# A change to a kernel

A Trainium2 kernel in raw Bass. Each change is traced through the code before it is run; then its result is given, and at the end why.

## The inputs

From the reference program:

~~~python
D_MODEL = 2048
BATCH = 1
SEQ = 256
DEPTH = 1
CHUNK = 64
N_META = 16
Q_BLOCK = 128
EPS = 1e-6
D_SSM = D_MODEL // 2
SSM_GROUP = 16
N_SSM_GROUPS = D_SSM // SSM_GROUP
SSM_STATE = 64
DT_MIN = 1e-3
DT_MAX = 1e-1
MLA_HEADS = 8
QK_NOPE = 128
QK_ROPE = 64
V_HEAD = 128
Q_LORA = 512
KV_LORA = 256
D_ATTN = MLA_HEADS * V_HEAD
ROPE_BASE = 10000.0
D_MIX = D_SSM + D_ATTN
D_IN = D_SSM + Q_LORA + KV_LORA + QK_ROPE
D_FF = 5504
CONV_W = 3
_first_inputs = first_inputs
_narrow_inputs = first_inputs
DEPTH_2 = 2
HEAD_DIM = 128
N_MIXERS = 4
HEADS_PER_MIXER = D_MODEL // HEAD_DIM // N_MIXERS
GROUP_WIDTH = HEADS_PER_MIXER * HEAD_DIM
MIX_WIDTH = N_MIXERS * GROUP_WIDTH
ROPE_THETA = 500000.0
ROPE_FRACTION = 4
NSA_KV_WIDTH = HEAD_DIM
NSA_CMP_BLOCK = 32
NSA_CMP_STRIDE = 16
NSA_CMP_HIDDEN = 256
NSA_SLC_BLOCK = 64
NSA_TOPK = 16
NSA_LOCAL_BLOCKS = 2
NSA_WINDOW = 512
DIFF_QK_DIM = HEAD_DIM // 2
D_FF_2 = 5632
CONV_WIDTH = 3
NEG_INF = -1e30
FORCE_SCORE = 1e9
def setup_inputs(seed=0):
    out = dict(first_inputs(seed))
    for name, value in second_inputs(seed + 1).items():
        if name != "x":
            out[name + "_2"] = value
    return out
def setup_inputs(seed=0):
    import zlib
    import numpy as np
    out = dict(_drawn_inputs(seed))
    spreads = {}
    factors = {'lam_re': 3.229,
     'norm_mix_pre_2': 8.0,
     'norm_mix_post_2': 8.0,
     'norm_mlp_pre_2': 8.0,
     'norm_mlp_post_2': 8.0,
     'nsa_pe_k_2': 8.0,
     'nsa_pe_v_2': 8.0,
     'nsa_cmp_k1_2': 8.0,
     'nsa_cmp_k2_2': 8.0,
     'nsa_cmp_v1_2': 8.0,
     'nsa_cmp_v2_2': 7.11,
     'fox_forget_bias_2': 8.0,
     'diff_lambda_2': 8.0,
     'diff_norm_2': 64.0,
     'mlp_conv_b_2': 28.234}
    for name, (base, spread) in spreads.items():
        noise = np.random.default_rng([zlib.crc32(name.encode()), seed]).standard_normal(out[name].shape)
        drawn = base * np.exp(spread * noise) if base else spread * noise
        out[name] = jnp.asarray(drawn.astype(out[name].dtype))
    for name, factor in factors.items():
        out[name] = (out[name] * factor).astype(out[name].dtype)
    return out
~~~

## The kernel

This version passes the check below. Parts that the changes do not touch are left out, as marked.

~~~python
import math
from contextlib import ExitStack
import concourse.bass as bass
import numpy as np
from concourse import mybir
F32 = mybir.dt.float32
F32R = mybir.dt.float32r
ALU = mybir.AluOpType
ACT = mybir.ActivationFunctionType
P = 128
D = 2048
DC = D // P
TILE = 2048
RAW = 4
EPS = 1e-6
NEG = -1e30
META, SEQ = 16, 256
T1 = META + SEQ
# ... lines 19 to 31 left out
T2 = SEQ
# ... lines 33 to 36 left out
SCALE_DIFF = 64 ** -0.5
# ... lines 38 to 47 left out
        at = [slots + h for h in range(halves)]
# ... lines 49 to 84 left out
    at = 0
# ... lines 86 to 96 left out
    for name, count, each in (("in", 15, 1), ("sums", 1, 1), ("q_b", 1, 4), ("sums", 1, 1), ("q_b", 2, 4), ("k_b", 1, 8), ("rstd_t", 1, 1),
                              ("rope", 1, 5), ("v_b", 1, 6)):
# ... lines 99 to 104 left out
TK = T1 - META + 2
def back_plan():
    plan, uses, banks = [], {}, 0
    for kind, count, each in (("glu", TILES1["glu"], 2), ("w_out", TILES1["w_out"], 2)):
# ... lines 109 to 112 left out
    at = 0
# ... lines 114 to 125 left out
FIRST2 = (0, NM2)
# ... lines 127 to 137 left out
V2 = {}
# ... lines 139 to 142 left out
    V2[_name] = _at
    _at += _n
NV2 = _at
C1 = dict(ident=0, ones=128, shift=256, rot=640, cos=768, sin=768 + T1, mask0=768 + 2 * T1, mask1=848 + 2 * T1,
          zero=1056 + 2 * T1)
NC1 = 1056 + 3 * T1
C2 = {}
_at = 0
for _name, _n in (("ident", 128), ("ones", 128), ("rot_h", 128), ("rot_d", 128), ("cos_h", 256), ("sin_h", 256),
                  ("cos_d", 256), ("sin_d", 256), ("causal", 256), ("tri_ge", 128), ("tri_le", 256),
                  ("past", 384), ("past_neg", 384), ("cmp", 32), ("cmp01", 2 * 16)):
# ... lines 154 to 159 stand in the diff
    return math.ldexp(math.floor(m * 2 ** bits) / 2 ** bits, e)
PI1 = _low_bits_off(TWO_PI, 11)
# ... lines 162 to 173 left out
    def at(self, name, shape, offset, dtype=F32):
        self.serial += 1
        return self.nc.alloc_sbuf_tensor_at(f"{name}_{self.serial}", shape, dtype, offset=self.base + offset)
R_RAW = 0
R_WHI = R_RAW + RAW * TILE * 4
R_X = R_WHI + RAW * TILE * 4
CH = T1 * 4
R_XN = R_X + 16 * CH
R_F = R_XN + 32 * CH
R_Y = R_F + 32 * CH
R_C = R_Y + 16 * CH
R_C_SIZE = NC2 * 4 + 64
R_V = R_C + (R_C_SIZE + 31) // 32 * 32
R_S = R_V + (max(NV1, NV2) * 4 + 31) // 32 * 32
R_END = 212864
def build(nc, ins, outs, dbg=None, upto=None):
    ctx = ExitStack()
    with ctx:
        b = Builder(nc, ctx)
        assert R_S + 24000 < R_END, (R_S, R_END)
        sem = lambda n: ctx.enter_context(nc.semaphore(n))
# ... lines 195 to 203 left out
        eps = b.at("eps", [P, 1], R_END - 64)
        unused = b.at("unused", [P, 1], R_END - 32)
        G = [ctx.enter_context(nc.psum_tensor(f"gemm{s}", [P, 512], F32)) for s in range(RAW)]
        A = [ctx.enter_context(nc.psum_tensor(f"att{s}", [P, 512], F32)) for s in range(4)]
        stream = ins["stream"]
        class Phase:
# ... lines 210 to 216 left out
            def sem(self, name):
                s = nc.alloc_semaphore(f"{self.name}_{name}")
                self.sems.append(s)
                return s
# ... lines 221 to 228 left out
        def clear_old(sp):
            for s in b.old_sems:
                sp.sem_clear(s)
# ... lines 232 to 243 stand in the diff
        sq0 = b.at("sq0", [P, 8, T1], R_Y + 8 * CH)
        qah = b.at("qa_hi", [P, 4, T1], R_XN, F32R)
        qal = b.at("qa_lo", [P, 4, T1], R_XN + 4 * CH, F32R)
        kvh = b.at("kv_hi", [P, 2, T1], R_XN + 8 * CH, F32R)
        kvl = b.at("kv_lo", [P, 2, T1], R_XN + 10 * CH, F32R)
        qn = b.at("q_nope", [P, 8, T1], R_XN + 12 * CH)
        qp = b.at("q_pe", [P, 4, T1], R_XN + 20 * CH)
# ... lines 251 to 325 left out
        with Phase("front") as ph:
# ... lines 327 to 339 left out
            (scored, masked, maxed, expd, inv, diag, p_turned, copied, valued, taken, reloaded) = (ph.sem(k) for k in (
                "scored", "masked", "maxed", "expd", "inv", "diag", "p_turned", "copied", "valued", "taken", "reloaded"))
            x_in = [ph.sem(f"x_in{k}") for k in range(4)]
            slot = lambda n: n % RAW
            bank = lambda use: G[use % 4]
            gain = lambda name, c: v1[:, V1[name] + c:V1[name] + c + 1]
            ident = lambda k: cst("ident", 128)[0:k, 0:k]
# ... lines 347 to 349 left out
            def _(sp):
                clear_old(sp)
                def load(n):
                    if n >= RAW:
                        sp.wait_ge(w_used, n - (RAW - 1))
                    wide = TILE if n < NB else PLAN1[n - NB][2]
                    sp.dma_start(raw[:, slot(n), 0:wide], ins["stream"][n][:, 0:wide]).then_inc(w_loaded[slot(n)], 16)
                def load_x(k):
                    sp.dma_start(xT[:, 4 * k:4 * k + 4, :], ins["hT"][:, 4 * k * T1:(4 * k + 4) * T1].rearrange(
                        "p (c t) -> p c t", c=4)).then_inc(x_in[k], 16)
# ... lines 360 to 366 stand in the diff
                load_x(2)
                load_x(3)
                load(2)
                sp.dma_start(braw[:, :, :, :], ins["s5"][:, 96:96 + 1024].rearrange("p (a q c) -> p a q c", a=2, c=16)).then_inc(s5_rest, 16)
                sp.dma_start(craw[:, :, :, :], ins["s5"][:, 1120:1120 + 1024].rearrange("p (a q c) -> p a q c", a=2, c=16)).then_inc(s5_rest, 16)
# ... lines 372 to 378 stand in the diff
                sp.wait_ge(bparted, 8)
                sp.wait_ge(parts, 8)
                sp.dma_start(xT[:, :, :], ins["hT"].rearrange("p (c t) -> p c t", c=DC)).then_inc(reloaded, 16)
                sp.wait_ge(reloaded, 16)
            @ph.block.gpsimd
            def _(pool):
# ... lines 385 to 387 left out
                for k in range(8):
                    pool.wait_ge(x_squared, 2 * k + 2)
# ... lines 390 to 459 left out
            def _(pe):
# ... lines 461 to 544 left out
                def side(n):
# ... lines 546 to 553 left out
                    else:
                        if 0 <= c - 2 < 8:
                            turn_y(c - 2)
                        if 0 <= c < 8:
                            taps(c)
# ... lines 559 to 565 stand in the diff
                    pe.wait_ge(x_low, c + 1)
# ... lines 567 to 646 left out
                def scores(u):
# ... lines 648 to 655 left out
                    pe.matmul(A[u % 2][0:nq, 0:nk], qp[rows, h // 2, q0:q0 + nq], kr[rows, 0:nk], start=False, stop=True,
                              skip_group_check=True).then_inc(scored, 1)
# ... lines 658 to 693 left out
            def _(act):
                def hi(n):
                    act.wait_ge(w_loaded[slot(n)], 16 * (n // RAW + 1))
                    if n >= RAW:
                        act.wait_ge(w_used, n - (RAW - 1))
                    wide = TILE if n < NB else PLAN1[n - NB][2]
                    act.copy(whi[:, slot(n), 0:wide], raw[:, slot(n), 0:wide]).then_inc(w_hi, 1)
                def root(std, bank_, dim):
                    act.activation(std, bank_[:, 0:T1], ACT.Sqrt, bias=eps[:, 0:1], scale=1.0 / dim).then_inc(rooted, 1)
# ... lines 703 to 752 left out
                def latent(c):
                    act.activation(qah[:, c, :] if c < 4 else kvh[:, c - 4, :], lat[:, 1 + c, :], ACT.Copy,
                                   scale=gain("q_a", c) if c < 4 else gain("kv_a", c - 4)).then_inc(l_high, 1)
# ... lines 756 to 828 left out
            def _(dve):
                count = [0]
# ... lines 831 to 964 left out
                def invert(std, k):
                    dve.wait_ge(rooted, k)
                    return dve.reciprocal(std, std).then_inc(inverted, 1)
# ... lines 968 to 1054 left out
                def weigh(u):
# ... lines 1056 to 1058 left out
                    dve.reciprocal(r, st[0:nq, 2, u % 4:u % 4 + 1]).then_inc(inv, 1)
# ... lines 1060 to 1062 left out
                    dve.tensor_scalar(dg[0:nq, u % 2, 0:nq], cst("ident", nq)[0:nq], r, None, ALU.mult).then_inc(diag, 1)
                def out(u):
# ... lines 1065 to 1069 left out
                    dve.tensor_copy(u1[:, 8 + h, q0:q0 + nq], G[u % 2][:, 0:nq]).then_inc(taken, 1)
                for s in range(U + 4):
# ... lines 1072 to 1075 left out
                    if s >= 4:
                        out(s - 4)
# ... lines 1078 to 1083 stand in the diff
        fp1 = b.at("f_pair1", [P, 2, DC, T2], R_F, F32R)
        gate = b.at("gate", [P, 4, TK], R_S)
        sq1 = b.at("sq1", [P, 4, TK], R_S + 4 * CH)
        by_rms = b.at("by_rms", [P, 4, TK], R_S + 8 * CH)
        rstd_s = b.at("rstd_ssm", [P, TK], R_S + 12 * CH)
        rstd_a = b.at("rstd_attn", [P, TK], R_S + 13 * CH)
# ... lines 1090 to 1095 left out
        sq_sum1 = b.at("squares1", [P, T2], R_S + 25 * CH)
        y2 = b.at("y2", [P, DC, T2], R_Y)
        U1 = UB + USES1
        F1 = sum(PASSES1)
        up_at1 = [sum(PASSES1[:p]) for p in range(len(PASSES1))]
        pass_of1 = lambda j: max(p for p in range(len(PASSES1)) if up_at1[p] <= j)
        keep = slice(T1 - TK, T1)
        tail = slice(META, T1)
        last = len(PASSES1) - 1
# ... lines 1105 to 1115 stand in the diff
            gain = lambda name, c: v1[:, V1[name] + c:V1[name] + c + 1]
            @ph.block.sync
# ... lines 1118 to 1123 stand in the diff
                        sp.dma_start(v2[:, :], ins["vec2"][0]).then_inc(v_loaded, 16)
                    sp.wait_ge(w_used, n - (RAW - 1))
# ... lines 1126 to 1131 stand in the diff
                    pool.wait_ge(bank_free, UB + USE1["dn", DC * last + c] + 1)
                    pool.memset(xT[:, c, tail], 0.0)
            @ph.block.tensor
            def _(pe):
# ... lines 1136 to 1202 left out
                for n in range(NB + 20, N1):
# ... lines 1204 to 1223 left out
                    if c == 0:
                        for i in range(2):
                            pe.wait_ge(w_lo, n + i + 1)
                            pe.wait_ge(bank_free, UB + use + i - 3)
                            for j in range(np_ - 1):
                                if i == 0:
                                    pe.wait_ge(f_low, up_at1[p] + j + 1)
                                pair_step(use + i, n + i, j, j, np_, fp1, every)
                        pe.wait_ge(f_low, up_at1[p] + np_)
                        for i in range(2):
                            pair_step(use + i, n + i, np_ - 1, np_ - 1, np_, fp1, every).then_inc(w_used, 1)
                    elif c >= 2:
# ... lines 1236 to 1238 left out
                            m = pair_step(use, n, j, j, np_, fp1, every)
# ... lines 1240 to 1249 stand in the diff
                    act.wait_ge(w_loaded[slot(n)], 16 * (n // RAW + 1))
                    act.wait_ge(w_used, n - (RAW - 1))
                    act.copy(whi[:, slot(n), 0:wide_of(n)], raw[:, slot(n), 0:wide_of(n)]).then_inc(w_hi, 1)
                def root(std, bank_, after, count, dim):
                    act.wait_ge(after, count)
                    act.activation(std, bank_[:, 0:TK], ACT.Sqrt, bias=eps[:, 0:1], scale=1.0 / dim).then_inc(rooted, 1)
                def sig(c):
                    if c >= 4:
                        act.wait_ge(z_done, c - 3)
                    act.activation(gate[:, c % 4, :], bank(USE1["glu", c // 2] + c % 2)[:, 0:TK], ACT.Sigmoid,
                                   bias=gain("b_glu", c)).then_inc(gated, 1)
                def ssm_out(c):
                    act.wait_ge(z_done, c + 1)
                    act.activation(op1[:, 0, c, :], u1[:, c, keep], ACT.Copy, scale=gain("ssm", c)).then_inc(s_high, 1)
# ... lines 1264 to 1267 left out
                    act.activation(sq1[:, c % 4, :], u1[:, c, keep], ACT.Square).then_inc(squared, 1)
# ... lines 1269 to 1307 left out
                for n in range(NB + 20, N1):
# ... lines 1309 to 1311 left out
                    if kind == "up":
# ... lines 1313 to 1322 left out
                        else:
# ... lines 1324 to 1326 left out
                            act.activation(cg1[:, j % 2, :], ug[:, j % 2, TK - T2:TK], ACT.Identity, bias=gain("conv_b", j),
                                           scale=gain("conv2", j)).then_inc(ident, 1)
# ... lines 1329 to 1337 left out
            def _(dve):
# ... lines 1339 to 1350 left out
                def invert(std, count):
                    dve.wait_ge(rooted, count)
                    dve.reciprocal(std, std).then_inc(inverted, 1)
# ... lines 1354 to 1399 left out
                for n in range(NB + 20, N1):
                    kind, k, wide = PLAN1[n - NB]
                    use = USE1[kind, k]
                    if kind == "up":
# ... lines 1404 to 1420 left out
                        else:
# ... lines 1422 to 1431 left out
                            dve.wait_ge(ident, j + 1)
# ... lines 1433 to 1435 left out
                            dve.scalar_tensor_tensor(out=dst, in0=u[:, 0:T2], scalar=gain("conv0", j), in1=dst,
                                                     op0=ALU.mult, op1=ALU.add).then_inc(conv, 1)
                        continue
                    p, c = divmod(k, DC)
# ... lines 1440 to 1445 stand in the diff
                    dve.tensor_tensor(y, y, bank(use)[:, T2:2 * T2], ALU.add).then_inc(bank_free, 1)
                    if p == last and 2 <= c < DC - 1:
                        if c >= 3:
# ... lines 1449 to 1455 stand in the diff
        xp2 = b.at("x_pair2", [P, 2, DC, T2], R_XN, F32R)
        fp2 = b.at("f_pair2", [P, 2, DC, T2], R_F, F32R)
        xh2, xl2, fh2, fl2 = xp2[:, 0, :, :], xp2[:, 1, :, :], fp2[:, 0, :, :], fp2[:, 1, :, :]
# ... lines 1459 to 1465 stand in the diff
        tok = b.at("token_rows", [P, 2, TOKW], R_Y + 10240)
# ... lines 1467 to 1495 left out
        st = b.at("stats2", [P, 4, 4], R_XT)
        gates = b.at("gates", [P, 2, 12], R_XT + 64)
        flog = b.at("log_forget", [P, 4, 8], R_XT + 192)
# ... lines 1499 to 1507 stand in the diff
        cv = b.at("conv2", [P, 2, T2], R_S + 12288)
        ac = b.at("acted2", [P, 2, T2], R_S + 14336)
        hid = b.at("hidden2", [P, 2, T2], R_S + 16384)
        kcmp = b.at("k_cmp", [P, CMPW], R_XT + 384)
        vcmp = b.at("v_cmp", [CMPW, 128], R_XT + 448)
# ... lines 1513 to 1555 left out
        def layer(l):
# ... lines 1557 to 1577 left out
            with Phase(f"layer{l}") as ph:
                (swapped, by_cos, by_sin, added, padded, summed, high, low, gated, fx, fe, fl_, lm, hidden, hidden_t,
                 hidden_hi, hidden_lo, scored, masked, expd, inv, diag, turned, copied, valued, taken_hi, taken, squared,
# ... lines 1581 to 1595 stand in the diff
                gain = lambda name, c: v2[:, V2[name] + c:V2[name] + c + 1]
                up_at = [sum(PASSES2[:p]) for p in range(len(PASSES2))]
                pass_of = lambda j: max(p for p in range(len(PASSES2)) if up_at[p] <= j)
                F2 = sum(PASSES2)
# ... lines 1600 to 1607 stand in the diff
                            sp.dma_start(v2[:, :], ins["vec2"][l + 1]).then_inc(v_loaded, 16)
                        wide = wide_of(n)
                        sp.wait_ge(w_used, n0 + n - (RAW - 1))
                        sp.dma_start(raw[:, slot(n), 0:wide], stream[n0 + n][:, 0:wide]).then_inc(w_loaded[slot(n)], 16)
                    b.issued = min(n0 + N2 + RAW, n_all)
                    sp.wait_ge(v_loaded, 16)
                @ph.block.gpsimd
                def _(pool):
                    def join(e):
                        for c in range(DC):
                            pool.wait_ge(scaled, DC * e + c + 1)
                            pool.tensor_tensor(X(c), X(c), scaled_y[:, c % 4, :], ALU.add).then_inc(joined, 1)
                    join(0)
                    pool.memset(kvc[:, :, T2:T1], 0.0)
                    pool.memset(tbh[:, :, 512:BW].bitcast(F32), 0.0)
                    pool.memset(tbl[:, :, 512:BW].bitcast(F32), 0.0)
                    pool.memset(hidh[:, :, :].bitcast(F32), 0.0)
                    pool.memset(hidl[:, :, :].bitcast(F32), 0.0).then_inc(padded, 1)
                    for c in range(14):
                        pool.wait_ge(bank_free, u0 + rope_after[c] + 1)
                        if c >= 2:
                            pool.wait_ge(added, c - 1)
                        pool.tensor_tensor(rope_a[:, c % 2, :], rope_in[c], cst(rope_of(c)[1], T2), ALU.mult).then_inc(by_cos, 1)
                    join(1)
                @ph.block.tensor
# ... lines 1633 to 1642 stand in the diff
                        return pe.matmul(bank(use)[:, 0:T2], wlo[:, slot(n), k * P:k * P + P], pairs[:, 0, c, :], start=False,
                                         stop=(k == nk - 1), skip_group_check=True)
# ... lines 1645 to 1652 stand in the diff
                        for c in range(DC):
                            pe.wait_ge(x_low, DC * e + c + 1)
# ... lines 1655 to 1667 left out
                    def turn_rstd():
                        pe.wait_ge(inverted, 2)
# ... lines 1670 to 1712 left out
                    def stick(q):
# ... lines 1714 to 1730 left out
                        if 2 <= q < 6:
# ... lines 1732 to 1735 left out
                            pe.matmul(A[3][:, 0:256], v4b[:, 0, h * P:(h + 1) * P], zmask[:, h % 2, 0:256], start=True, stop=False,
                                      skip_group_check=True)
                            pe.matmul(A[3][:, 128:256], v4b[:, 1, h * P:(h + 1) * P], zmask[:, h % 2, 256:STICK], start=False, stop=True,
                                      skip_group_check=True).then_inc(z_value, 1)
# ... lines 1740 to 1772 left out
                    for n, (kind, k, wide, mid, end) in enumerate(PLAN2):
# ... lines 1774 to 1867 left out
                        elif kind == "dn":
                            p, c = divmod(k, DC)
                            np_ = PASSES2[p]
                            if c == 0:
                                for i in range(2):
                                    pe.wait_ge(w_lo, n0 + n + i + 1)
                                    pe.wait_ge(bank_free, u0 + use + i - 3)
                                    for j in range(np_ - 1):
                                        if i == 0:
                                            pe.wait_ge(f_low, up_at[p] + j + 1)
                                        pair_step(use + i, n + i, j, j, np_, fp2)
                                pe.wait_ge(f_low, up_at[p] + np_)
                                for i in range(2):
                                    pair_step(use + i, n + i, np_ - 1, np_ - 1, np_, fp2).then_inc(w_used, 1)
                            elif c >= 2:
                                pe.wait_ge(bank_free, u0 + use - 3)
                                for j in range(np_):
                                    m = pair_step(use, n, j, j, np_, fp2)
# ... lines 1886 to 1895 stand in the diff
                @ph.block.scalar
                def _(act):
                    def hi(n):
                        if n0 + n >= n_all:
                            return
                        wide = wide_of(n)
                        act.wait_ge(w_loaded[slot(n)], 16 * ((n0 + n) // RAW + 1))
                        act.wait_ge(w_used, n0 + n - (RAW - 1))
                        act.copy(whi[:, slot(n), 0:wide], raw[:, slot(n), 0:wide]).then_inc(w_hi, 1)
# ... lines 1905 to 1949 left out
                    def side(z):
# ... lines 1951 to 1972 left out
                        if 0 <= n < 4:
# ... lines 1974 to 1976 left out
                            act.activation(sqd[:, n, :], od[:, n, :], ACT.Square).then_inc(squared, 1)
                        if 2 <= n < 6:
                            act.wait_ge(rms_sum, n - 1)
                            act.activation(sqd[:, n - 2, :], A[(n - 1) % 2][:, 0:T2], ACT.Sqrt, bias=eps[:, 0:1],
                                           scale=1.0 / 128).then_inc(d_rooted, 1)
                        if 3 <= n < 7:
                            act.wait_ge(chain, 2 * (n - 3) + 3)
                            act.activation(fh2[:, 12 + n - 3, :], odn[:, n - 3, :], ACT.Copy).then_inc(d_high, 1)
# ... lines 1985 to 1993 stand in the diff
                            act.wait_ge(y_summed, c - 3)
                        if e == 1 and c >= 5:
                            act.wait_ge(gathered, c - 4)
# ... lines 1997 to 2015 stand in the diff
                            act.wait_ge(conv, 2 * k)
# ... lines 2017 to 2024 left out
                        if odd and j >= 2:
                            act.wait_ge(hid_done, j - 1)
                        dst = (cg, cv)[odd][:, j % 2, :]
                        col = j + F2 * odd
                        act.activation(dst, whole[:, k % 2, :], ACT.Identity, bias=gain("conv_b", col), scale=gain("conv2", col)).then_inc(ident, 1)
                        if odd and j + 1 in (*up_at, F2):
                            high_f(j)
                    def high_f(j):
                        act.wait_ge(hid_done, j + 1)
                        act.activation(fh2[:, j - up_at[pass_of(j)], :], hid[:, j % 2, :], ACT.Copy).then_inc(f_high, 1)
# ... lines 2035 to 2064 left out
                def _(dve):
# ... lines 2066 to 2140 left out
                        dve.tensor_scalar(dg[:, u % 2, :], cst("ident", P), r, keep, ALU.mult,
                                          *([ALU.mult] if keep is not None else [])).then_inc(diag, 1)
                    hi_of = [None] * U
                    count = 0
# ... lines 2145 to 2183 left out
                    def side(z):
# ... lines 2185 to 2204 left out
                        if 2 <= n < 6:
                            h = n - 2
                            dve.wait_ge(d_rooted, h + 1)
                            dve.reciprocal(sqd[:, h, :], sqd[:, h, :]).then_inc(chain, 1)
# ... lines 2209 to 2218 left out
                    def scaled_out(dst, out, scale):
                        return dve.scalar_tensor_tensor(out=dst, in0=out, scalar=scale, in1=rstd_x[:, :], op0=ALU.mult, op1=ALU.mult)
                    def low_x(c, e):
                        dve.wait_ge(x_high, DC * e + c + 1)
                        dve.scalar_tensor_tensor(out=xl2[:, c, :], in0=X(c), scalar=gain(("mix_pre", "mlp_pre")[e], c),
                                                 in1=xh2[:, c, :].bitcast(F32), op0=ALU.mult, op1=ALU.subtract).then_inc(x_low, 1)
                    def invert(std, count):
# ... lines 2226 to 2240 stand in the diff
                        low_x(DC - 2, e)
                        low_x(DC - 1, e)
                        lo(FIRST2[e] + 3)
                        invert(rstd_x[:, :], 2 * e + 2)
                    def low_f(j):
                        dve.wait_ge(f_high, j + 1)
                        at = j - up_at[pass_of(j)]
                        dve.tensor_tensor(fl2[:, at, :], hid[:, j % 2, :], fh2[:, at, :].bitcast(F32), ALU.subtract).then_inc(f_low, 1)
                    def up(n, k):
# ... lines 2250 to 2257 left out
                        if k == 0:
                            dve.wait_ge(inverted, 4)
# ... lines 2260 to 2293 left out
                    def evac(n, kind, k):
# ... lines 2295 to 2307 left out
                        elif kind in ("b", "c", "d"):
                            if kind == "b" and k == 0:
                                dve.wait_ge(scored, first_of[0])
                            q4, k4, scale = dict(b=(q4b, k4b, SCALE2), c=(q4c, k4c, SCALE2), d=(q4d, k4d, SCALE_DIFF))[kind]
# ... lines 2312 to 2343 left out
                    for n, (kind, k, wide, mid, end) in enumerate(PLAN2):
# ... lines 2345 to 2362 left out
                        if kind == "w2":
                            for e in range(4):
                                c = 4 * k + e
                                dve.wait_ge(part_done, c + 1)
                                dve.tensor_tensor(y2[:, c, :], y2[:, c, :], bank(USE2[kind, k] + e)[:, 0:T2], ALU.add).then_inc(bank_free, 1)
# ... lines 2368 to 2372 left out
                        side(end)
# ... lines 2374 to 2406 stand in the diff
    if t.shape[1] < TILE:
        t = np.concatenate([t, np.zeros((P, TILE - t.shape[1]), t.dtype)], axis=1)
    return t
def _cols(w, first, count, width=P, nk=DC):
    rows = [k * P for k in range(nk)]
    return [_pack(w, rows, slice(first + width * c, first + width * (c + 1))) for c in range(count)]
# ... lines 2413 to 2423 left out
def lay_out(x):
# ... lines 2425 to 2496 left out
    last = np.zeros_like(vec2[0])
# ... lines 2498 to 2518 left out
def constants():
    f = np.float32
    eye, ones = np.eye(P, dtype=f), np.ones((P, P), f)
# ... lines 2522 to 2531 left out
    c1 = np.concatenate([eye, ones, *shift, _swap(64, 32), cos, sin, *masks, np.zeros((P, T1), f)], axis=1)
# ... lines 2533 to 2536 left out
    for rot, block in ((32, 128), (16, 64)):
# ... lines 2538 to 2548 left out
    c2 = np.concatenate([eye, ones, _swap(128, 16), _swap(64, 8), *tab, causal, tri_ge, tri_le, past, past_neg, cmp_neg,
# ... lines 2550 to 2554 left out
def kernel(**inputs):
# ... lines 2556 to 2559 left out
    arrays, ins = {}, {}
    for name, a in laid.items():
        assert a.shape == _SHAPES[name]
        arrays[f"in_{name}_dram"] = a
        ins[name] = nc.dram_tensor(f"in_{name}_dram", a.shape, mybir.dt.from_np(a.dtype), kind="ExternalInput").ap()
# ... lines 2565 to 2569 left out
~~~

## The check

Each version is built for the chip and then run in the instruction-level simulator with its race detector on. The run must end, and the outputs must be finite and agree with the reference within bounds. A version can fail by a data race, a semaphore race, a deadlock, NaN or inf, wrong values, a read of memory that it has not written, or a refusal by the build. The simulator fills memory that was never written with NaN and refuses most reads of bytes that still belong to an earlier tile.

## Change 1, to the kernel above

~~~diff
--- before.py
+++ after.py
@@ -154,6 +154,8 @@
     C2[_name] = _at
     _at += _n
 NC2 = _at
+HEAD = 256
+assert all(table["ident"] == 0 and table["ones"] == 128 for table in (C1, C2))
 TWO_PI = 2 * math.pi
 def _low_bits_off(x, bits):
     m, e = math.frexp(x)
@@ -232,12 +234,14 @@
         xT = b.at("xT", [P, DC, T1], R_X)
         xh = b.at("xh", [P, DC, T1], R_XN, F32R)
         xl = b.at("xl", [P, DC, T1], R_XN + 16 * CH, F32R)
-        c1 = b.at("const1", [P, NC1], R_C)
+        c0 = b.at("const0", [P, HEAD], R_C)
+        c1 = b.at("const1", [P, NC1 - HEAD], R_C + 4 * HEAD)
         v1 = b.at("vec1", [P, NV1], R_V)
         u1 = b.at("u", [P, 16, T1], R_Y)
         cur = {"c": c1, "map": C1}
         def cst(name, n):
-            return cur["c"][:, cur["map"][name]:cur["map"][name] + n]
+            at = cur["map"][name]
+            return c0[:, at:at + n] if at < HEAD else cur["c"][:, at - HEAD:at - HEAD + n]
         NB = TILES1["w_in"] + TILES1["q_b"] + TILES1["kv_b"]
         UB = USES0
         BLK = 4 * J1
@@ -360,7 +364,8 @@
                 sp.dma_start(s5raw[:, :], ins["s5"][:, 0:96]).then_inc(s5_in, 16)
                 sp.dma_start(v1[:, :], ins["vec1"]).then_inc(v_in, 16)
                 load_x(0)
-                sp.dma_start(c1[:, 0:C1["rot"]], ins["const1"][:, 0:C1["rot"]]).then_inc(c_in, 16)
+                sp.dma_start(c0[:, :], ins["const1"][:, 0:HEAD]).then_inc(c_in, 16)
+                sp.dma_start(c1[:, 0:C1["rot"] - HEAD], ins["const1"][:, HEAD:C1["rot"]]).then_inc(c_in, 16)
                 load(0)
                 load_x(1)
                 load(1)
@@ -372,7 +377,7 @@
                 load(3)
                 sp.wait_ge(x_summed, 8)
                 sp.dma_start(dm[:, :], ins["s5"][:, 2144:2144 + 512]).then_inc(d_in, 16)
-                sp.dma_start(c1[:, C1["rot"]:NC1], ins["const1"][:, C1["rot"]:NC1]).then_inc(c_rest, 16)
+                sp.dma_start(c1[:, C1["rot"] - HEAD:NC1 - HEAD], ins["const1"][:, C1["rot"]:NC1]).then_inc(c_rest, 16)
                 for n in range(RAW, NB + RAW):
                     load(n)
                 b.issued = NB + RAW
@@ -559,7 +564,7 @@
                             turn_b(c)
                             shift(c)
                             turn_u(c)
-                pe.wait_ge(c_in, 16)
+                pe.wait_ge(c_in, 32)
                 for n in range(2):
                     pe.wait_ge(w_lo, n + 1)
                 for c in range(DC):
@@ -1078,6 +1083,10 @@
                     if s in LATE:
                         side(20 + LATE.index(s))
         v2 = b.at("vec2", [P, NV2], R_V)
+        R_XT, R_FT = R_XN + 2 * DC * T2 * 4, R_F + 2 * DC * T2 * 4
+        by_token = b.at("by_token", [P, 4], R_XT + 992)
+        root_t, nought = by_token[:, 0:2], by_token[:, 2:4]
+        c2 = b.at("const2", [P, NC2 - HEAD], R_C + 4 * HEAD)
         gp = b.at("g_pair", [P, 2, 8, TK], R_XN, F32R)
         xp1 = b.at("x_pair1", [P, 2, DC, TK], R_XN, F32R)
         op1 = b.at("out_pair1", [P, 2, DC, TK], R_F, F32R)
@@ -1105,11 +1114,11 @@
         with Phase("back") as ph:
             (made, g_high, g_low, a_high, a_low, gated, z_done, s_high, s_low, a_squared, a_summed, squared, summed, x_done,
              x_high, x_low, x_squared, x_summed, rooted, inverted, parted, u_copied, u_added, u_scaled, ident, conv, acted,
-             hid_done, f_high, f_low, halved, y_squared, gathered, y_summed, v_loaded) = (ph.sem(k) for k in (
+             hid_done, f_high, f_low, halved, y_squared, gathered, y_summed, v_loaded, c_loaded) = (ph.sem(k) for k in (
                  "made", "g_high", "g_low", "a_high", "a_low", "gated", "z_done", "s_high", "s_low", "a_squared", "a_summed",
                  "squared", "summed", "x_done", "x_high", "x_low", "x_squared", "x_summed", "rooted", "inverted", "parted",
                  "u_copied", "u_added", "u_scaled", "ident", "conv", "acted", "hid_done", "f_high", "f_low", "halved",
-                 "y_squared", "gathered", "y_summed", "v_loaded"))
+                 "y_squared", "gathered", "y_summed", "v_loaded", "c_loaded"))
             slot = lambda n: n % RAW
             bank = lambda use: G[(UB + use) % 4]
             wide_of = lambda n: PLAN1[n - NB][2] if n < N1 else PLAN2[n - N1][2]
@@ -1118,6 +1127,8 @@
             def _(sp):
                 clear_old(sp)
                 for n in range(b.issued, N1 + RAW):
+                    if n == NB + 24 + RAW:
+                        sp.dma_start(c2[:, :], ins["const2"][:, HEAD:NC2]).then_inc(c_loaded, 16)
                     if n == N1 - DC + 2 + RAW:
                         sp.wait_ge(conv, 2 * F1)
                         sp.wait_ge(ident, F1)
@@ -1126,6 +1137,7 @@
                     sp.dma_start(raw[:, slot(n), 0:wide_of(n)], stream[n][:, 0:wide_of(n)]).then_inc(w_loaded[slot(n)], 16)
                 b.issued = N1 + RAW
                 sp.wait_ge(v_loaded, 16)
+                sp.wait_ge(c_loaded, 16)
             @ph.block.gpsimd
             def _(pool):
                 for c in range(DC):
@@ -1240,10 +1252,16 @@
                         m.then_inc(w_used, 1)
                     if p == last and c == DC - 1:
                         pe.wait_ge(gathered, DC - 3)
-                        pe.matmul(A[0][:, 0:T2], cst("ones", 128), sq_sum1[:, :], start=True, stop=False)
+                        pe.matmul(A[0][:, 0:2], cst("ident", P), nought, start=True, stop=False, skip_group_check=True)
+                        for h in range(2):
+                            pe.matmul(A[0][:, h:h + 1], sq_sum1[:, h * P:h * P + P], cst("ones", 1), start=False, stop=False,
+                                      skip_group_check=True)
                         for i in (DC - 2, DC - 1):
                             pe.wait_ge(y_squared, i + 1)
-                            pe.matmul(A[0][:, 0:T2], cst("ones", 128), sq1[:, i % 4, 0:T2], start=False, stop=(i == DC - 1)).then_inc(y_summed, 1)
+                            for h in range(2):
+                                m = pe.matmul(A[0][:, h:h + 1], sq1[:, i % 4, h * P:h * P + P], cst("ones", 1), start=False,
+                                              stop=(i == DC - 1), skip_group_check=True)
+                            m.then_inc(y_summed, 1)
             @ph.block.scalar
             def _(act):
                 def hi(n):
@@ -1440,6 +1458,8 @@
                     lo(n + 2)
                     x = xT[:, c, tail]
                     y = x if p < last else y2[:, c, :]
+                    if p == last and c == 0:
+                        dve.memset(nought, 0.0)
                     dve.wait_ge(w_used, n + 1)
                     dve.tensor_tensor(y, x, bank(use)[:, 0:T2], ALU.add).then_inc(halved, 1)
                     dve.wait_ge(halved, k + 1)
@@ -1449,7 +1469,6 @@
                             dve.wait_ge(gathered, c - 2)
                         dve.wait_ge(y_squared, c)
                         dve.tensor_tensor(sq_sum1[:, :], sq_sum1[:, :], sq1[:, (c - 1) % 4, 0:T2], ALU.add).then_inc(gathered, 1)
-        c2 = b.at("const2", [P, NC2], R_C)
         cur.update(c=c2, map=C2)
         X = lambda i: (xT[:, i, META:T1] if isinstance(i, int)
                        else xT[:, bass.ds(i, 1), META:T1].rearrange("p o t -> p (o t)"))
@@ -1459,7 +1478,6 @@
         R_FL = R_F + DC * T2 * 4
         R_D = R_S
         R_B = R_S + 12288
-        R_XT, R_FT = R_XN + 2 * DC * T2 * 4, R_F + 2 * DC * T2 * 4
         q4a = b.at("q4_a", [P, 4, T2], R_Y)
         qr = b.at("q_turned", [P, 4, T2], R_Y + 4096)
         kvs = b.at("k_rest", [P, 2, T2], R_Y + 8192)
@@ -1499,9 +1517,9 @@
         lamb = b.at("lambda", [P, 16], R_XT + 320)
         rstd_t = b.at("rstd_token", [P, 2], R_XT + 960)
         rstd_x = b.at("rstd_x", [P, T2], R_XT + 1024)
-        rstd_y = b.at("rstd_y", [P, T2], R_FT)
         sq_sum = b.at("squares", [P, T2], R_FT + 1024)
         sq = b.at("sq2", [P, 4, T2], R_S)
+        sq_x = b.at("sq_x", [P, 8, T2], R_S + 8192)
         scaled_y = b.at("y_scaled", [P, 4, T2], R_S + 4096)
         whole = b.at("u_whole", [P, 2, T2], R_S + 8192)
         cg = b.at("conv_gate2", [P, 2, T2], R_S + 10240)
@@ -1581,15 +1599,14 @@
                  rms_sum, d_rooted, chain, d_high, d_low, part_done, z_scored, z_abs, z_log, z_plus, z_cut, z_masked, z_sum, z_arg,
                  z_weigh, z_value, z_high, z_low, y_squared, y_summed, rooted, inverted, scaled, joined, x_high, x_low,
                  x_squared, x_summed, r_turned, u_copied, u_scaled, ident, conv, acted, hid_done, f_high, f_low, d_half,
-                 halved, v_loaded, gathered) = (ph.sem(k) for k in (
+                 halved, v_loaded, gathered, spread) = (ph.sem(k) for k in (
                      "swapped", "by_cos", "by_sin", "added", "padded", "summed", "high", "low", "gated", "fx", "fe", "fl", "lm",
                      "hidden", "hidden_t", "hidden_hi", "hidden_lo", "scored", "masked", "expd", "inv", "diag", "turned",
                      "copied", "valued", "taken_hi", "taken", "squared", "rms_sum", "d_rooted", "chain", "d_high", "d_low",
                      "part_done", "z_scored", "z_abs", "z_log", "z_plus", "z_cut", "z_masked", "z_sum", "z_arg", "z_weigh",
                      "z_value", "z_high", "z_low", "y_squared", "y_summed", "rooted", "inverted", "scaled", "joined", "x_high",
                      "x_low", "x_squared", "x_summed", "r_turned", "u_copied", "u_scaled", "ident", "conv", "acted", "hid_done",
-                     "f_high", "f_low", "d_half", "halved", "v_loaded", "gathered"))
-                c_loaded = ph.sem("c_loaded") if l == 0 else None
+                     "f_high", "f_low", "d_half", "halved", "v_loaded", "gathered", "spread"))
                 slot = lambda n: (n0 + n) % RAW
                 bank = lambda use: G[(u0 + use) % 4]
                 wide_of = lambda n: PLAN2[n % N2][2]
@@ -1600,8 +1617,6 @@
                 @ph.block.sync
                 def _(sp):
                     clear_old(sp)
-                    if l == 0:
-                        sp.dma_start(c2[:, :], ins["const2"]).then_inc(c_loaded, 16)
                     for n in range(max(0, b.issued - n0), min(N2 + RAW, n_all - n0)):
                         if n == NM2 + 2 * F2 + 2 * DC + RAW:
                             sp.wait_ge(conv, 4 * F2)
@@ -1633,10 +1648,15 @@
                 def _(pe):
                     def sum_y(c, e):
                         pe.wait_ge(y_squared, DC * e + c + 1)
-                        pe.matmul(A[0][:, 0:T2], cst("ones", 128), sq[:, c % 4, :], start=(c == 0), stop=(c == DC - 1)).then_inc(y_summed, 1)
+                        if c == 0:
+                            pe.matmul(A[0][:, 0:2], cst("ident", P), nought, start=True, stop=False, skip_group_check=True)
+                        for i in range(2):
+                            m = pe.matmul(A[0][:, i:i + 1], sq[:, c % 4, i * P:i * P + P], cst("ones", 1), start=False, stop=(c == DC - 1),
+                                          skip_group_check=True)
+                        m.then_inc(y_summed, 1)
                     def sum_x(c, e):
                         pe.wait_ge(x_squared, DC * e + c + 1)
-                        pe.matmul(A[1][:, 0:T2], cst("ones", 128), sq[:, c % 4, :], start=(c == 0), stop=(c == DC - 1)).then_inc(x_summed, 1)
+                        pe.matmul(A[1][:, 0:T2], cst("ones", 128), sq_x[:, c % 8, :], start=(c == 0), stop=(c == DC - 1)).then_inc(x_summed, 1)
                     def pair_step(use, n, k, c, nk, pairs):
                         both = bank(use)[:, :].rearrange("p (a t) -> p a t", a=2)
                         pe.matmul(both, whi[:, slot(n), k * P:k * P + P], pairs[:, :, c, :], start=(k == 0), stop=False, skip_group_check=True)
@@ -1645,8 +1665,10 @@
                     def join(e):
                         n = FIRST2[e]
                         use = USE2[PLAN2[n][:2]]
-                        if l == 0 and e == 0:
-                            pe.wait_ge(c_loaded, 16)
+                        pe.wait_ge(inverted, 2 * e + 1)
+                        for i in range(2):
+                            m = pe.matmul(A[2][:, i * P:i * P + P], root_t[:, i:i + 1].to_broadcast([P, P]), cst("ident", P), start=True, stop=True)
+                        m.then_inc(spread, 1)
                         for i in range(2):
                             pe.wait_ge(w_lo, n0 + n + i + 1)
                             pe.wait_ge(bank_free, u0 + use + i - 3)
@@ -1886,10 +1908,16 @@
                                 m.then_inc(w_used, 1)
                             if p == len(PASSES2) - 1 and c == DC - 1:
                                 pe.wait_ge(gathered, DC - 3)
-                                pe.matmul(A[0][:, 0:T2], cst("ones", 128), sq_sum[:, :], start=True, stop=False)
+                                pe.matmul(A[0][:, 0:2], cst("ident", P), nought, start=True, stop=False, skip_group_check=True)
+                                for h in range(2):
+                                    pe.matmul(A[0][:, h:h + 1], sq_sum[:, h * P:h * P + P], cst("ones", 1), start=False, stop=False,
+                                              skip_group_check=True)
                                 for i in (DC - 2, DC - 1):
                                     pe.wait_ge(y_squared, DC + i + 1)
-                                    pe.matmul(A[0][:, 0:T2], cst("ones", 128), sq[:, i % 4, :], start=False, stop=(i == DC - 1)).then_inc(y_summed, 1)
+                                    for h in range(2):
+                                        m = pe.matmul(A[0][:, h:h + 1], sq[:, i % 4, h * P:h * P + P], cst("ones", 1), start=False,
+                                                      stop=(i == DC - 1), skip_group_check=True)
+                                    m.then_inc(y_summed, 1)
                         side(end)
                         if n == 3:
                             turn_rstd()
@@ -1985,9 +2013,9 @@
                         q, odd = divmod(z - Z_STICK, 2)
                         if odd and 0 <= q < 6:
                             stick(q)
-                    def root(std, bank_, after, count):
+                    def root(std, sums, after, count):
                         act.wait_ge(after, count)
-                        act.activation(std, bank_[:, 0:T2], ACT.Sqrt, bias=eps[:, 0:1], scale=1.0 / D).then_inc(rooted, 1)
+                        act.activation(std, sums, ACT.Sqrt, bias=eps[:, 0:1], scale=1.0 / D).then_inc(rooted, 1)
                     def square_y(c, e, free):
                         act.wait_ge(bank_free, u0 + free)
                         if e == 0 and c >= 4:
@@ -1997,19 +2025,20 @@
                         act.activation(sq_sum[:, :] if (c, e) == (0, 1) else sq[:, c % 4, :], y2[:, c, :], ACT.Square).then_inc(y_squared, 1)
                     def join(e):
                         if e == 0:
-                            act.activation(rstd_y[:, :], A[0][:, 0:T2], ACT.Sqrt, bias=eps[:, 0:1], scale=1.0 / D).then_inc(rooted, 1)
+                            act.activation(root_t, A[0][:, 0:2], ACT.Sqrt, bias=eps[:, 0:1], scale=1.0 / D).then_inc(rooted, 1)
                         else:
-                            root(rstd_y[:, :], A[0], y_summed, DC)
+                            root(root_t, A[0][:, 0:2], y_summed, DC)
+                        hi(FIRST2[e] + 2)
                         pre = ("mix_pre", "mlp_pre")[e]
                         for c in range(DC):
-                            if c in (5, 10):
-                                hi(FIRST2[e] + 2 + c // 10)
+                            if c == 12:
+                                hi(FIRST2[e] + 3)
                             act.wait_ge(joined, DC * e + c + 1)
                             act.activation(xh2[:, c, :], X(c), ACT.Copy, scale=gain(pre, c)).then_inc(x_high, 1)
-                            if DC * e + c >= 4:
-                                act.wait_ge(x_summed, DC * e + c - 3)
-                            act.activation(sq[:, c % 4, :], X(c), ACT.Square).then_inc(x_squared, 1)
-                        root(rstd_x[:, :], A[1], x_summed, DC * e + DC)
+                            if c >= 8:
+                                act.wait_ge(x_summed, DC * e + c - 7)
+                            act.activation(sq_x[:, c % 8, :], X(c), ACT.Square).then_inc(x_squared, 1)
+                        root(rstd_x[:, :], A[1][:, 0:T2], x_summed, DC * e + DC)
                     def up(n, k):
                         j, odd = divmod(k, 2)
                         if odd:
@@ -2226,15 +2255,15 @@
                         dve.wait_ge(rooted, count)
                         dve.reciprocal(std, std).then_inc(inverted, 1)
                     def join(e):
-                        invert(rstd_y[:, :], 2 * e + 1)
-                        dve.wait_ge(inverted, 2 * e + 1)
+                        invert(root_t, 2 * e + 1)
+                        dve.wait_ge(spread, e + 1)
                         post = ("carry", "mix_post")[e]
                         for c in range(DC):
                             if DC * e + c >= 4:
                                 dve.wait_ge(joined, DC * e + c - 3)
-                            dve.scalar_tensor_tensor(out=scaled_y[:, c % 4, :], in0=y2[:, c, :], scalar=gain(post, c), in1=rstd_y[:, :],
+                            dve.scalar_tensor_tensor(out=scaled_y[:, c % 4, :], in0=y2[:, c, :], scalar=gain(post, c), in1=A[2][:, 0:T2],
                                                      op0=ALU.mult, op1=ALU.mult).then_inc(scaled, 1)
-                            if c == 9:
+                            if c == 12:
                                 lo(FIRST2[e] + 2)
                             if c >= 2:
                                 low_x(c - 2, e)
@@ -2374,33 +2403,49 @@
         for l in range(LAYERS):
             layer(l)
         with Phase("store") as ph:
-            rooted, inverted, scaled, joined, stored = (ph.sem(k) for k in ("rooted", "inverted", "scaled", "joined", "stored"))
+            rooted, inverted, spread, scaled, joined, own_scaled, own_joined, stored = (ph.sem(k) for k in (
+                "rooted", "inverted", "spread", "scaled", "joined", "own_scaled", "own_joined", "stored"))
+            own = [c for c in range(DC) if c % 3 == 2]
+            given = [c for c in range(DC) if c % 3 != 2]
+            slot_of = lambda k: G[k // 2 % 4][:, k % 2 * T2:k % 2 * T2 + T2]
             @ph.block.scalar
             def _(act):
-                act.activation(rstd_y[:, :], A[0][:, 0:T2], ACT.Sqrt, bias=eps[:, 0:1], scale=1.0 / D).then_inc(rooted, 1)
+                act.activation(root_t, A[0][:, 0:2], ACT.Sqrt, bias=eps[:, 0:1], scale=1.0 / D).then_inc(rooted, 1)
+            @ph.block.tensor
+            def _(pe):
+                pe.wait_ge(inverted, 1)
+                for i in range(2):
+                    m = pe.matmul(A[2][:, i * P:i * P + P], root_t[:, i:i + 1].to_broadcast([P, P]), cst("ident", P), start=True, stop=True)
+                m.then_inc(spread, 1)
             @ph.block.vector
             def _(dve):
                 dve.wait_ge(rooted, 1)
-                dve.reciprocal(rstd_y[:, :], rstd_y[:, :]).then_inc(inverted, 1)
-                dve.wait_ge(inverted, 1)
+                dve.reciprocal(root_t, root_t).then_inc(inverted, 1)
+                dve.wait_ge(spread, 1)
                 for c in range(DC):
-                    if c >= 4:
-                        dve.wait_ge(joined, c - 3)
-                    dve.scalar_tensor_tensor(out=scaled_y[:, c % 4, :], in0=y2[:, c, :],
-                                             scalar=v2[:, V2["carry"] + c:V2["carry"] + c + 1], in1=rstd_y[:, :],
-                                             op0=ALU.mult, op1=ALU.mult).then_inc(scaled, 1)
+                    mine = c in own
+                    k = (own if mine else given).index(c)
+                    if not mine and k >= 4:
+                        dve.wait_ge(joined, k - 3)
+                    dve.scalar_tensor_tensor(out=slot_of(k) if mine else scaled_y[:, k % 4, :], in0=y2[:, c, :],
+                                             scalar=v2[:, V2["carry"] + c:V2["carry"] + c + 1], in1=A[2][:, 0:T2],
+                                             op0=ALU.mult, op1=ALU.mult).then_inc(own_scaled if mine else scaled, 1)
+                    if mine:
+                        dve.wait_ge(own_scaled, k + 1)
+                        dve.tensor_tensor(X(c), X(c), slot_of(k), ALU.add).then_inc(own_joined, 1)
             @ph.block.gpsimd
             def _(pool):
-                for c in range(DC):
-                    pool.wait_ge(scaled, c + 1)
-                    pool.tensor_tensor(X(c), X(c), scaled_y[:, c % 4, :], ALU.add).then_inc(joined, 1)
+                for k, c in enumerate(given):
+                    pool.wait_ge(scaled, k + 1)
+                    pool.tensor_tensor(X(c), X(c), scaled_y[:, k % 4, :], ALU.add).then_inc(joined, 1)
             @ph.block.sync
             def _(sp):
                 clear_old(sp)
-                for c in range(0, DC, 4):
-                    sp.wait_ge(joined, c + 4)
-                    sp.dma_start(outs[:, c:c + 4, :], xT[:, c:c + 4, META:T1]).then_inc(stored, 16)
-                sp.wait_ge(stored, 64)
+                for a, z in ((0, 4), (4, 8), (8, 12), (12, 14), (14, 16)):
+                    sp.wait_ge(joined, sum(c < z for c in given))
+                    sp.wait_ge(own_joined, sum(c < z for c in own))
+                    sp.dma_start(outs[:, a:z, :], xT[:, a:z, META:T1]).then_inc(stored, 16)
+                sp.wait_ge(stored, 80)
 def _pack(w, rows, cols):
     k = [w[r:r + P][:, cols] for r in rows]
     t = np.concatenate(k, axis=1)
~~~

### Trace

1. The hunks in order.
- `HEAD = 256`: `ident` and `ones` become `c0` at `R_C`; `c1` and `c2` start at `R_C + 1024`; `cst` subtracts `HEAD`.
- Front: two DMAs on `c_in`, PE waits for 32; the `c_rest` destination is shifted.
- New `by_token` at `R_XT + 992`: `root_t` is columns 0:2, `nought` columns 2:4.
- Back: the `c2` DMA moves here, at `n == NB + 24 + RAW`, on `c_loaded`.
- Back PE: sums of squares go per token into `A[0][:, 0:2]`, opened by `ident` times `nought`.
- Back DVE: `dve.memset(nought, 0.0)` at `p == last and c == 0`.
- Layer: `rstd_y` removed, `sq_x` with 8 slots at `R_S + 8192`, new `spread`, broadcast matmuls into `A[2]`, `hi` and `lo` moved.
- Store: DVE joins five chunks itself through `G` banks; five output DMAs.

2. Constants in front. `c0` holds 256 columns, 1024 bytes. `c1[:, 0:384]` takes `const1[:, 256:640]`; `cst("shift")` at 256 reads `c1[:, 0:]`. Could a wait on `c_in` pass with one DMA landed? Both DMAs add 16 and `pe.wait_ge(c_in, 32)` needs the full 32, which closes it for PE. Any other wait on `c_in` would lie in left-out lines.

3. Does the early `c2` DMA overwrite `c1` while it is read? SP issues it at the top of trip `NB + 28`, after trip `NB + 27` waited `w_used >= NB + 24`. That is four tiles into the loop starting at `NB + 20`. The printed back code reads only `ident` and `ones`, now in `c0`, which this DMA does not touch. `sp.wait_ge(c_loaded, 16)` ends the phase, replacing the removed `pe.wait_ge(c_loaded, 16)`. Other readers of `c1` in back would be in left-out lines.

4. Placement of `by_token`. `R_XT = R_XN + 32768`. `xp1` covers 2·16·258·4 = 33024 bytes from `R_XN`, so up to `R_XT + 256`. `by_token` covers `R_XT + 992` to `+1008`, between `rstd_t` (960 to 968) and `rstd_x` (1024). `vcmp` at 448 with 512 bytes ends at 960. No printed back or layer tensor overlaps it.

5. Who orders `memset(nought)` before PE reads it? The memset has no `then_inc`. The DVE instructions from it on at `c == 0` are: memset, `wait_ge(w_used)`, an add with `halved`, `wait_ge(halved, k + 1)`, an add with `bank_free`. PE reads `nought` after `pe.wait_ge(gathered, DC - 3)`, value 13. `gathered` rises once for each c from 2 to 14, so 13 is reached at c = 14. The Trainium skill, "PSUM — Partial Sum Buffer", gives VectorE a strict FIFO queue and says engine-attached increments fire on completion. Fourteen trips with same-engine waits on later instructions lie between the memset and that increment. The wait on `gathered` is the closing line, though only through queue order. The bytes lay in front's `xl` (up to `R_XN + 34816`), a phase boundary earlier.

6. Accumulation in `A[0]`. The same page says a first matmul clears the written-bits of the whole bank on the 32-partition quadrants it writes, and sets them for its own columns. The opener, `start=True`, writes zeros to columns 0:2 on 128 partitions and sets both bits. Then `sq_sum1[:, h*128:...]` as the stationary operand and `ones[:, 0:1]` as the moving one add the sum over 128 features to column h, with token `h*128 + p` on partition p. `sq_sum1` holds chunks 0 to 13; i = 14 and 15 follow after `y_squared` reaches 15 and 16. Both columns accumulate with one clear only. In `sum_y` the opener at c = 0 must follow ACT's root of e = 0. It waits for `y_squared >= 1`, an ACT increment issued long after that root, which `inverted` already confirmed.

7. The spread. `out[m, n] = sum_k root_t[k, i] * ident[k, n] = root_t[n, i]`, so `A[2][:, i*128 + n]` is the inverse root of token `i*128 + n` on every partition, as `rstd_y` was. The second `start=True` clears bits but not data, and nothing accumulates. The chain for e = 0 is `rooted` 1, `inverted` 1, `spread` 1; for e = 1 it is `rooted` 3, `inverted` 3, `spread` 2. The stationary operand is a zero-step fp32 SBUF pattern with dim 0 stepping partitions; whether the build accepts that step, the Trainium skill does not say.

8. Can PE overwrite `A[2]` while DVE reads it? DVE's last read is at c = 15, followed by `low_x(14)` and `low_x(15)`, and PE's join waits for `x_low` up to `DC*e + 16`. PE writes after that wait are ordered. For e = 1 the spread waits for `inverted >= 3`, which DVE raises after its earlier work. Other users of `A[2]` (attention) are left out. The scale has one PSUM input, with `y2` and the gain in SBUF, which is legal.

9. `sq_x` covers `R_S + 8192` to `+16384`, over `whole`, `cg`, `cv`, `ac` and `R_B`. In ring terms, c = 8 waits for `x_summed >= DC*e + 1`, the read of slot 0; c = 15 waits for `DC*e + 8`, slot 7. For e = 1 and c < 8 the wait is dropped, but ACT's root of e = 0 waited for `x_summed >= 16`. Do attention tensors at `R_B` still have readers? The join of e = 1 starts after `y_summed >= 16`, which depends on the `w2` outputs. The writers of `whole` come after `inverted >= 4` or in left-out lines.

10. Can the moved `hi` and `lo` deadlock? `hi(FIRST2[e] + 2)` waits for `w_used >= n0 + FIRST2[e] - 1`, from earlier tiles. `hi(FIRST2[e] + 3)` at c = 12 waits for `w_used >= n0 + FIRST2[e]`, also from tiles before the join. `lo(FIRST2[e] + 2)` at c = 12 needs the first of these. PE's join needs `w_lo` only for the first two tiles. No cycle forms.

11. Store. `own` is 2, 5, 8, 11, 14 and `given` has 11 chunks. `slot_of(k)` gives `G[0][0:256]`, `G[0][256:512]`, `G[1][0:256]`, `G[1][256:512]`, `G[2][0:256]`: distinct, fp32, DVE only. `dve.wait_ge(own_scaled, k + 1)` orders write before read. Given k = 4 (c = 6) waits for `joined >= 1`, the reader of slot 0; k = 10 waits for 7, the reader k = 6 of slot 2. SP waits for (`joined`, `own_joined`): z = 4 needs (3, 1), z = 8 (6, 2), z = 12 (8, 4), z = 14 (10, 4), z = 16 (11, 5). Five DMAs give `stored` 80.

12. Weighing. No printed line gives a certain fault. The riskiest new access is PE's read of `nought`, whose memset carries no increment; `pe.wait_ge(gathered, DC - 3)` closes it. Next come the `c2` DMA over `c1`, gated by `w_used >= NB + 24`, and the broadcast stationary operand. The forecast is a pass, with a data race as the likeliest alternative.

Verdict before the run: it passes the check (chance of passing: 62 in 100).

### Result

The version passed the check.

## Why change 1 passed

A near version read memory that it had not written, or went out of bounds:

~~~text
RuntimeError: Attempt to read data for sbuf tensor const2_68_3715 (id: 73) accessed memory that's potentially conflicting with
  - const1_9_57 (line 176, 
~~~

From that version to this one (the hunks that bear on the fault; 12 others are left out):

~~~diff
--- before.py
+++ after.py
@@ -155,4 +155,6 @@
     _at += _n
 NC2 = _at
+HEAD = 256
+assert all(table["ident"] == 0 and table["ones"] == 128 for table in (C1, C2))
 TWO_PI = 2 * math.pi
 def _low_bits_off(x, bits):
@@ -233,10 +235,12 @@
         xh = b.at("xh", [P, DC, T1], R_XN, F32R)
         xl = b.at("xl", [P, DC, T1], R_XN + 16 * CH, F32R)
-        c1 = b.at("const1", [P, NC1], R_C)
+        c0 = b.at("const0", [P, HEAD], R_C)
+        c1 = b.at("const1", [P, NC1 - HEAD], R_C + 4 * HEAD)
         v1 = b.at("vec1", [P, NV1], R_V)
         u1 = b.at("u", [P, 16, T1], R_Y)
         cur = {"c": c1, "map": C1}
         def cst(name, n):
-            return cur["c"][:, cur["map"][name]:cur["map"][name] + n]
+            at = cur["map"][name]
+            return c0[:, at:at + n] if at < HEAD else cur["c"][:, at - HEAD:at - HEAD + n]
         NB = TILES1["w_in"] + TILES1["q_b"] + TILES1["kv_b"]
         UB = USES0
@@ -361,5 +365,6 @@
                 sp.dma_start(v1[:, :], ins["vec1"]).then_inc(v_in, 16)
                 load_x(0)
-                sp.dma_start(c1[:, 0:C1["rot"]], ins["const1"][:, 0:C1["rot"]]).then_inc(c_in, 16)
+                sp.dma_start(c0[:, :], ins["const1"][:, 0:HEAD]).then_inc(c_in, 16)
+                sp.dma_start(c1[:, 0:C1["rot"] - HEAD], ins["const1"][:, HEAD:C1["rot"]]).then_inc(c_in, 16)
                 load(0)
                 load_x(1)
@@ -1079,6 +1084,8 @@
                         side(20 + LATE.index(s))
         v2 = b.at("vec2", [P, NV2], R_V)
-        c2 = b.at("const2", [P, NC2], R_C)
-        assert (C1["ident"], C1["ones"]) == (C2["ident"], C2["ones"]) == (0, 128)
+        R_XT, R_FT = R_XN + 2 * DC * T2 * 4, R_F + 2 * DC * T2 * 4
+        by_token = b.at("by_token", [P, 4], R_XT + 992)
+        root_t, nought = by_token[:, 0:2], by_token[:, 2:4]
+        c2 = b.at("const2", [P, NC2 - HEAD], R_C + 4 * HEAD)
         gp = b.at("g_pair", [P, 2, 8, TK], R_XN, F32R)
         xp1 = b.at("x_pair1", [P, 2, DC, TK], R_XN, F32R)
@@ -1122,5 +1129,5 @@
                 for n in range(b.issued, N1 + RAW):
                     if n == NB + 24 + RAW:
-                        sp.dma_start(c2[:, 256:NC2], ins["const2"][:, 256:NC2]).then_inc(c_loaded, 16)
+                        sp.dma_start(c2[:, :], ins["const2"][:, HEAD:NC2]).then_inc(c_loaded, 16)
                     if n == N1 - DC + 2 + RAW:
                         sp.wait_ge(conv, 2 * F1)
~~~

The easiest break was moving the `const2` load into the back phase while `ident` and `ones` stay in use at `R_C`.

The near version declared `c2 = b.at("const2", [P, NC2], R_C)` but loaded only `c2[:, 256:NC2]`. Its first 256 columns, 1024 bytes, had been written under the name `const1` only. After `cur.update(c=c2, map=C2)`, `cst("ident", P)` and `cst("ones", ...)` read those bytes as `const2`. The rule is the simulator's and stands in the message: a read of `const2_68_3715` that conflicts with `const1_9_57` is refused, because the bytes still belong to the earlier tensor. The message, as far as it is printed, does not name the reader. The bytes held the right values, so this refusal likely concerns the checker only.

The kernel before the change loaded all of `c2` under its own name and waited on `c_loaded`. This version keeps the head in `c0`, starts `c1` and `c2` at `R_C + 4 * HEAD`, and sends both names through `return c0[:, at:at + n] if at < HEAD`. The DMA into `c2[:, :]` fills the whole tensor, and `sp.wait_ge(c_loaded, 16)` ends the back phase.

The zero-step operand `root_t[:, i:i + 1].to_broadcast([P, P])` built and simulated; on a chip it is not run.

The trace in hindsight. The forecast was right. Steps 2 and 3 decided it: `ident` and `ones` live in `c0`, outside the `c2` DMA. Step 3 treated the risk as an overwrite race, and neither step named ownership by tensor name. 

The pass settles, in the build and simulator only: the zero-step stationary operand (step 7), the `nought` read ordered through `gathered` (step 5), other `c_in` waits and back readers of `c1` (steps 2, 3).

Steps 2, 3, 8 and 9 rested on left-out lines, and step 5 could not see whether another front tensor held the bytes after `xl`. Step 4 took `vcmp` from printed shapes but could not see the other tensors; step 10 assumed, with part of the PE code left out, when `w_used` rises.

To carry over. When a tensor is declared over the bytes of an earlier one and only part of it is reloaded, check that every column read under the new name was written under that name. Columns that stay in place while the rest of their tensor is reloaded under a new name can be kept in a tensor of their own, as `c0` is here, or be reloaded under the new name too, as in the kernel before the change.
